# A change to a kernel

A Trainium2 kernel in Tile for eight cores. Each change is traced through the code before it is run; then its result is given, and at the end why.

## The inputs

From the reference program:

~~~python
D_MODEL = 1024
BATCH = 1
SEQ = 256
DEPTH = 1
ATTN_HEADS = 8
ATTN_HEAD_DIM = 64
ATTN_WIDTH = ATTN_HEADS * ATTN_HEAD_DIM
MOBA_BLOCK = 256
MOBA_TOP_K = 3
Q_BLOCK = 128
MLSTM_HEADS = 4
MLSTM_HEAD_DIM = 128
MLSTM_WIDTH = MLSTM_HEADS * MLSTM_HEAD_DIM
MLSTM_CHUNK = 128
CONV_WIDTH = 4
FFN_HIDDEN = -(-8 * D_MODEL // (3 * 256)) * 256
NORM_EPS = 1e-6
IN_SPLITS = (ATTN_WIDTH, ATTN_WIDTH, ATTN_WIDTH,
             MLSTM_WIDTH, MLSTM_WIDTH, MLSTM_WIDTH, MLSTM_WIDTH,
             MLSTM_HEADS, MLSTM_HEADS, D_MODEL, D_MODEL)
IN_WIDTH = sum(IN_SPLITS)
kernel_name = 'hybrid_moba_mlstm_swiglu'
_drawn_inputs = setup_float32
def setup_float32(seed: int = 0) -> dict:
    key = jax.random.key(0)
    ks = jax.random.split(key, 16)
    f32 = jnp.float32
    nrm = lambda k, shp: jax.random.normal(k, shp, f32)
    return {
        'x': nrm(ks[0], (BATCH, SEQ, D_MODEL)),
        'mix_norm_g': 1.0 + 0.02 * nrm(ks[1], (DEPTH, D_MODEL)),
        'w_in': nrm(ks[2], (DEPTH, D_MODEL, IN_WIDTH)) * D_MODEL ** -0.5,
        'conv_qk': nrm(ks[3], (DEPTH, CONV_WIDTH, 2 * MLSTM_WIDTH)) * CONV_WIDTH ** -0.5,
        'b_igate': 0.1 * nrm(ks[4], (DEPTH, MLSTM_HEADS)),
        'b_fgate': jnp.linspace(3.0, 6.0, MLSTM_HEADS, dtype=f32)[None, :] + 0.1 * nrm(ks[5], (DEPTH, MLSTM_HEADS)),
        'mlstm_norm_g': 1.0 + 0.02 * nrm(ks[6], (DEPTH, MLSTM_WIDTH)),
        'w_out_attn': nrm(ks[7], (DEPTH, ATTN_WIDTH, D_MODEL)) * ATTN_WIDTH ** -0.5,
        'w_out_mlstm': nrm(ks[8], (DEPTH, MLSTM_WIDTH, D_MODEL)) * MLSTM_WIDTH ** -0.5,
        'w_o': nrm(ks[9], (DEPTH, D_MODEL, D_MODEL)) * D_MODEL ** -0.5,
        'ffn_norm_g': 1.0 + 0.02 * nrm(ks[10], (DEPTH, D_MODEL)),
        'w_ffn_gate': nrm(ks[11], (DEPTH, D_MODEL, FFN_HIDDEN)) * D_MODEL ** -0.5,
        'w_ffn_up': nrm(ks[12], (DEPTH, D_MODEL, FFN_HIDDEN)) * D_MODEL ** -0.5,
        'w_ffn_down': nrm(ks[13], (DEPTH, FFN_HIDDEN, D_MODEL)) * FFN_HIDDEN ** -0.5,
        'final_norm_g': 1.0 + 0.02 * nrm(ks[14], (D_MODEL,)),
    }
def setup_float32(seed=0):
    import zlib
    import numpy as np
    out = dict(_drawn_inputs(seed))
    spreads = {}
    factors = {'mix_norm_g': 2.738,
     'b_igate': 64.0,
     'mlstm_norm_g': 5.43,
     'ffn_norm_g': 4.402,
     'final_norm_g': 8.265}
    for name, (base, spread) in spreads.items():
        noise = np.random.default_rng([zlib.crc32(name.encode()), seed]).standard_normal(out[name].shape)
        drawn = base * np.exp(spread * noise) if base else spread * noise
        out[name] = jnp.asarray(drawn.astype(out[name].dtype))
    for name, factor in factors.items():
        out[name] = (out[name] * factor).astype(out[name].dtype)
    return out
def setup_inputs():
    return {k: jnp.asarray(v).astype(jnp.bfloat16) for k, v in setup_float32(0).items()}
~~~

## The kernel

This version passes the check below.

~~~python
from concourse import bass, mybir
BF = mybir.dt.bfloat16
F32 = mybir.dt.float32
A = mybir.AluOpType
F = mybir.ActivationFunctionType
AX = mybir.AxisListType
ALL8 = ("core_a", "core_b", "hbm")
P = 128
NEG = -1.0e30
EPS = 1e-6
def input_shard_spec():
    return {
        "w_out_attn": (None, None, ALL8),
        "w_out_mlstm": (None, None, ALL8),
        "w_o": (None, None, ALL8),
        "w_ffn_gate": (None, None, ALL8),
        "w_ffn_up": (None, None, ALL8),
        "w_ffn_down": (None, ALL8, None),
    }
def kernel(tc, ins, outs):
    nc = tc.nc
    out = outs[0]
    x = ins["x"][0]
    w_in = ins["w_in"][0]
    sb = tc.sbuf_pool(name="sb", bufs=1)
    ps_cm = tc.psum_pool(name="ps", bufs=7)
    ph_cm = tc.psum_pool(name="ph", bufs=1)
    with sb as sb, ps_cm as ps, ph_cm as ph, tc.manual_schedule():
        def T(name, shape, dt=BF):
            return sb.tile(shape, dt, name=name)
        def PS(name):
            return ps.tile([P, 512], F32, name=name, tag="ps")
        mm = nc.tensor.matmul
        H = [slice(0, P), slice(P, 256)]
        def kp(ap):
            return ap.rearrange("(k p) n -> p k n", p=P)
        xt = [T(f"xt{i}", [P, 1024]) for i in range(2)]
        vecA, vecB, vecC = T("vecA", [8, P]), T("vecB", [4, 2, P]), T("vecC", [17, P])
        wif = T("wif", [P, 8, 8])
        bias_if = T("bias_if", [P, 8])
        nc.scalar.dma_start(out=vecA[:], in_=ins["mix_norm_g"][0].rearrange("(k p) -> k p", p=P))
        for i in range(2):
            nc.sync.dma_start(out=xt[i][:], in_=x[i * P:(i + 1) * P, :])
        nc.sync.dma_start(out=wif[:], in_=kp(w_in[:, 3584:3592]))
        nc.gpsimd.dma_start(out=bias_if[:, 0:4], in_=ins["b_igate"][0:1, :].broadcast_to([P, 4]))
        nc.gpsimd.dma_start(out=bias_if[:, 4:8], in_=ins["b_fgate"][0:1, :].broadcast_to([P, 4]))
        onesb = T("onesb", [P, 512])
        ident = T("ident", [P, P])
        identf = T("identf", [P, P], F32)
        onesf = T("onesf", [P, P], F32)
        eps_t = T("eps_t", [P, 1], F32)
        nhalf = T("nhalf", [P, 2], F32)
        nc.vector.memset(eps_t[:], EPS)
        nc.vector.memset(onesb[:], 1.0)
        nc.vector.memset(onesf[:], 1.0)
        nc.vector.memset(nhalf[:], -0.5)
        nc.gpsimd.affine_select(out=ident[:], in_=onesb[:, 0:P], compare_op=A.is_equal, fill=0.0, base=0,
                                pattern=[[-1, P]], channel_multiplier=1)
        nc.gpsimd.affine_select(out=identf[:], in_=onesf[:], compare_op=A.is_equal, fill=0.0, base=0,
                                pattern=[[-1, P]], channel_multiplier=1)
        wz = T("wz", [P, 1], F32)
        nc.scalar.activation(wz[:], eps_t[:], F.Softplus)
        def keep_warm(n):
            d = PS("warm")
            for _ in range(n):
                mm(d[:], lhsT=onesb[:, 0:P], rhs=onesb[:], start=True, stop=True)
        keep_warm(7)
        pid = nc.partition_id()
        hm = (pid >= 4)
        m_id = pid % 4
        head_off = pid * P + hm * 1024
        wq, wk = T("wq", [P, 8, P]), T("wk", [P, 8, P])
        wv, wo_ = T("wv", [P, 8, P]), T("wo_", [P, 8, P])
        wga, wgm = T("wga", [P, 8, P]), T("wgm", [P, 8, P])
        nc.sync.dma_start(out=wq[:], in_=kp(w_in[:, bass.ds(head_off, P)]))
        nc.sync.dma_start(out=vecB[:], in_=ins["conv_qk"][0].rearrange("j (c n) -> j c n", c=2)[:, :, bass.ds(m_id * P, P)])
        nc.sync.dma_start(out=wk[:], in_=kp(w_in[:, bass.ds(head_off + 512, P)]))
        nc.sync.dma_start(out=wv[:], in_=kp(w_in[:, bass.ds(head_off + 1024, P)]))
        nc.sync.dma_start(out=wo_[:], in_=kp(w_in[:, bass.ds(head_off + 1536, P)]))
        nc.sync.dma_start(out=vecC[0:8, :], in_=ins["ffn_norm_g"][0].rearrange("(k p) -> k p", p=P))
        nc.sync.dma_start(out=vecC[8:16, :], in_=ins["final_norm_g"].rearrange("(k p) -> k p", p=P))
        nc.sync.dma_start(out=vecC[16:17, :], in_=ins["mlstm_norm_g"][0:1, bass.ds(m_id * P, P)])
        nc.sync.dma_start(out=wga[:], in_=kp(w_in[:, bass.ds(pid * P + 3592, P)]))
        nc.sync.dma_start(out=wgm[:], in_=kp(w_in[:, bass.ds(pid * P + 4616, P)]))
        wao, wmo, woo = T("wao", [P, 4, P]), T("wmo", [P, 4, P]), T("woo", [P, 8, P])
        nc.sync.dma_start(out=wao[:], in_=kp(ins["w_out_attn"][0]))
        nc.sync.dma_start(out=wmo[:], in_=kp(ins["w_out_mlstm"][0]))
        nc.sync.dma_start(out=woo[:], in_=kp(ins["w_o"][0]))
        wfg = [T(f"wfg{j}", [P, 4, 384]) for j in range(2)]
        wfu = [T(f"wfu{j}", [P, 4, 352]) for j in range(2)]
        wfd = T("wfd", [P, 3, 1024])
        wd = ins["w_ffn_down"][0]
        def halves(nm, shape, dt=BF):
            return [T(f"{nm}{j}", shape, dt) for j in range(2)]
        y_my, y_all = halves("y_my", [P, P]), halves("y_all", [P, 8, P])
        mg_my, mg_all = halves("mg_my", [P, P]), halves("mg_all", [P, 8, P])
        h2_my, h2_all = halves("h2_my", [P, P]), T("h2_all", [P, 8, 256])
        x2_my, x2o = T("x2_my", [P, 256]), T("x2o", [P, 8, 32])
        sq_my, sq_all = halves("sq_my", [P, 1], F32), halves("sq_all", [P, 8, 1], F32)
        nb = (160, 96)
        pt_my = [T(f"pt_my{j}", [P, 8, nb[j]]) for j in range(2)]
        pt_all = [T(f"pt_all{j}", [P, 8, nb[j]]) for j in range(2)]
        fo_my, fo_all = T("fo_my", [P, 256]), T("fo_all", [P, 8, 256])
        h2_h = [h2_all[:, :, H[j]] for j in range(2)]
        shared = [t[:] for t in y_all + mg_all + [h2_all, x2o] + sq_all + pt_all + [fo_all]]
        with tc.collective(replica_groups=[list(range(8))], shared_outs=shared, sems=12) as cc:
            def send(k, dst, src):
                cc.remote_dma_broadcast_einops(dst, src, remote_sem=cc.sems[k], repeat="R p f -> S p R f")
            def recv(k, dst):
                cc.wait_inc(cc.sems[k], 16, acquire=[dst])
            def bc_rows(dst, cols, n=2):
                for i in range(n):
                    mm(dst[:, i * P:(i + 1) * P], lhsT=cols[:, i:i + 1].broadcast_to([P, P]), rhs=identf[:], start=True, stop=True)
            junk = T("junk", [P, 1024])
            ss1, rs1 = T("ss1", [P, 2], F32), T("rs1", [P, 2], F32)
            vA = T("vA", [P, 8], F32)
            hT = T("hT", [P, 8, 256])
            rbc = T("rbc", [P, 256], F32)
            pv = PS("pv")
            mm(pv[:, 0:8], lhsT=vecA[:], rhs=ident[0:8, 0:8], start=True, stop=True)
            nc.vector.tensor_copy(vA[:], pv[:, 0:8])
            for i in range(2):
                nc.scalar.activation(junk[:], xt[i][:], F.Square, accum_out=ss1[:, i:i + 1])
            for k in range(8):
                pt = PS("pt")
                for i in range(2):
                    mm(pt[:, i * P:(i + 1) * P], lhsT=xt[i][:, k * P:(k + 1) * P], rhs=ident[:], start=True, stop=True)
                if k in (4, 6, 7):
                    nc.scalar.activation(hT[:, k, :], pt[:, 0:256], F.Copy, scale=vA[:, k:k + 1])
                else:
                    nc.vector.tensor_scalar(hT[:, k, :], pt[:, 0:256], vA[:, k:k + 1], None, op0=A.mult)
            keep_warm(1)
            pgt = ph.tile([P, 512], F32, name="pgt")
            def proj_T(dst, w):
                for k in range(8):
                    mm(dst, lhsT=w[:, k, :], rhs=hT[:, k, :], start=(k == 0), stop=(k == 7))
            def proj_gates():
                proj_T(pgt[:, 0:256], wga)
                proj_T(pgt[:, 256:512], wgm)
            xres = T("xres", [P, 2, P])
            with tc.If(pid < 4) as cmp:
                bT = [T(f"bT{h}", [P, 384]) for h in range(2)]
                it = T("it", [P, 384])
                slt, sl2 = T("slt", [P, 8], F32), T("sl2", [P, 2], F32)
                nc.gpsimd.iota(it[:, 0:128], pattern=[[1, 128]], base=0, channel_multiplier=0, allow_small_or_imprecise_dtypes=True)
                nc.gpsimd.iota(it[:, 128:384], pattern=[[1, 256]], base=0, channel_multiplier=0, allow_small_or_imprecise_dtypes=True)
                for h in range(8):
                    nc.gpsimd.memset(slt[:, h:h + 1], 2.0 ** -(h + 1))
                nc.gpsimd.tensor_copy(sl2[:], slt[:, bass.ds(m_id * 2, 2)])
                nc.gpsimd.tensor_scalar(ss1[:], ss1[:], 1.0 / 1024, EPS, op0=A.mult, op1=A.add)
                nc.gpsimd.tensor_tensor(rs1[:], ss1[:], nhalf[:], op=A.pow)
                qz = [T(f"qz{h}", [P, 256]) for h in range(2)]
                vz = [T(f"vz{h}", [P, 2, P]) for h in range(2)]
                kT = T("kTa", [P, 256])
                for h in range(2):
                    nc.vector.memset(qz[h][:], 0.0)
                    nc.vector.memset(vz[h][:], 0.0)
                for h in range(2):
                    nc.vector.tensor_scalar(bT[h][:], it[:], sl2[:, h:h + 1], None, op0=A.mult)
                    for c in (0, 256):
                        nc.gpsimd.affine_select(out=bT[h][:, c:c + P], in_=bT[h][:, c:c + P], compare_op=A.is_ge, fill=NEG,
                                                base=0, pattern=[[-1, P]], channel_multiplier=1)
                for i in range(2):
                    nc.gpsimd.tensor_copy(xres[:, i, :], xt[i][:, bass.ds(pid * P, P)])
                prb, pq, pk, pvv = PS("prb"), PS("pq"), PS("pk"), PS("pvv")
                bc_rows(prb, rs1)
                proj_T(pq[:, 0:256], wq)
                proj_T(pk[:, 0:256], wk)
                nc.scalar.copy(rbc[:], prb[:, 0:256])
                nc.scalar.activation(wz[:], eps_t[:], F.Exp)
                for h in range(2):
                    r = slice(h * 64, h * 64 + 64)
                    nc.vector.scalar_tensor_tensor(qz[h][r, :], pq[r, 0:256], 0.125, rbc[r, :], op0=A.mult, op1=A.mult)
                nc.vector.tensor_tensor(kT[:], pk[:, 0:256], rbc[:], op=A.mult)
                S = [PS("S") for h in range(2)]
                for h in range(2):
                    mm(S[h][:, 0:384], lhsT=ident[:], rhs=bT[h][:], start=True, stop=False)
                    mm(S[h][:, 0:128], lhsT=qz[h][:, 0:128], rhs=kT[:, 0:128], start=False, stop=False)
                    mm(S[h][:, 128:384], lhsT=qz[h][:, 128:256], rhs=kT[:], start=False, stop=True)
                for i in range(2):
                    for k in range(8):
                        mm(pvv[:, H[i]], lhsT=hT[:, k, H[i]], rhs=wv[:, k, :], start=(k == 0), stop=(k == 7))
                nmx, sme, rse = T("nmx", [P, 4], F32), T("sme", [P, 4], F32), T("rse", [P, 4], F32)
                Pm = [T(f"Pm{h}", [P, 384]) for h in range(2)]
                PT = [T(f"PT{h}", [P, 384]) for h in range(2)]
                rng = (slice(0, 128), slice(128, 384))
                keep_warm(3)
                for c in range(4):
                    i, h = c // 2, c % 2
                    nc.vector.tensor_reduce(nmx[:, c:c + 1], S[h][:, rng[i]], axis=AX.X, op=A.max, negate=True)
                    nc.scalar.activation(Pm[h][:, rng[i]], S[h][:, rng[i]], F.Exp, bias=nmx[:, c:c + 1], accum_out=sme[:, c:c + 1])
                    if h:
                        for g in range(2):
                            nc.scalar.activation(vz[g][:, i, g * 64:g * 64 + 64], pvv[:, i * P + g * 64:i * P + g * 64 + 64],
                                                 F.Copy, scale=rs1[:, i:i + 1])
                pp = []
                for c in range(4):
                    i, h = c // 2, c % 2
                    nc.vector.reciprocal(rse[:, c:c + 1], sme[:, c:c + 1])
                    nc.vector.tensor_scalar(Pm[h][:, rng[i]], Pm[h][:, rng[i]], rse[:, c:c + 1], None, op0=A.mult)
                    if h == 0:
                        pp = [PS("pp"), PS("pp")]
                    for j in ((0,), (1, 2))[i]:
                        mm(pp[h][:, j * P:(j + 1) * P], lhsT=Pm[h][:, j * P:(j + 1) * P], rhs=ident[:], start=True, stop=True)
                    if h:
                        po = PS("po")
                        nc.vector.tensor_copy(PT[0][:, rng[i]], pp[0][:, rng[i]])
                        nc.scalar.copy(PT[1][:, rng[i]], pp[1][:, rng[i]])
                        n = 0
                        for g in range(2):
                            for j in range(i + 1):
                                mm(po[:, 0:128], lhsT=vz[g][:, j, :], rhs=PT[g][:, (i + j) * P:(i + j + 1) * P],
                                   start=(n == 0), stop=(n == 2 * i + 1))
                                n += 1
                        nc.vector.tensor_copy(y_my[i][:], po[:, 0:128])
                proj_gates()
            with cmp.Else():
                m = m_id
                tri = T("tri", [P, P], F32)
                maskT = T("maskT", [P, P], F32)
                zr, bif2 = T("zr", [P, 256], F32), T("bif2", [P, 2], F32)
                wif2 = T("wif2", [P, 8, 2])
                pre = [T(f"pre{n}", [P, 259]) for n in range(2)]
                va = T("va", [P, 2, 132])
                dq = [T(f"dq{j}", [P, P]) for j in range(4)]
                dk = [T(f"dk{j}", [P, P]) for j in range(4)]
                vB = T("vB", [P, 8], F32)
                nrs, hrs1 = T("nrs", [P, 2], F32), T("hrs1", [P, 2], F32)
                pvb, pg, prb, pq = PS("pvb"), PS("pg"), PS("prb"), PS("pq")
                for c in range(2):
                    mm(pvb[:, 4 * c:4 * c + 4], lhsT=vecB[:, c, :], rhs=ident[0:4, 0:4], start=True, stop=True)
                nc.vector.tensor_copy(vB[:], pvb[:, 0:8])
                nc.gpsimd.affine_select(out=tri[:], in_=onesf[:], compare_op=A.is_ge, fill=0.0, base=0,
                                        pattern=[[1, P]], channel_multiplier=-1)
                nc.gpsimd.memset(zr[:], 0.0)
                for i in range(2):
                    nc.gpsimd.memset(pre[i][:, 0:3], 0.0)
                nc.gpsimd.memset(va[:, :, 128:129], 1.0)
                nc.gpsimd.tensor_scalar(ss1[:], ss1[:], 1.0 / 1024, EPS, op0=A.mult, op1=A.add)
                nc.gpsimd.tensor_tensor(rs1[:], ss1[:], nhalf[:], op=A.pow)
                for j in range(2):
                    nc.gpsimd.tensor_copy(wif2[:, :, j:j + 1], wif[:, :, bass.ds(m + 4 * j, 1)])
                nc.gpsimd.tensor_copy(bif2[:, 0:1], bias_if[:, bass.ds(m, 1)])
                nc.gpsimd.tensor_scalar(bif2[:, 1:2], bias_if[:, bass.ds(m + 4, 1)], -1.0, None, op0=A.mult)
                nc.gpsimd.tensor_scalar(nrs[:], rs1[:], -1.0, None, op0=A.mult)
                nc.gpsimd.tensor_scalar(hrs1[:], rs1[:], 0.5, None, op0=A.mult)
                for j in range(4):
                    nc.gpsimd.tensor_scalar(dk[j][:], ident[:], vB[:, 4 + j:5 + j], None, op0=A.mult)
                nc.gpsimd.tensor_scalar(maskT[:], tri[:], 1.0, 1.0e30, op0=A.subtract, op1=A.mult)
                for i in range(2):
                    nc.gpsimd.tensor_copy(xres[:, i, :], xt[i][:, bass.ds(pid * P, P)])
                for i in range(2):
                    for k in range(8):
                        mm(pg[:, 2 * i:2 * i + 2], lhsT=hT[:, k, H[i]], rhs=wif2[:, k, :], start=(k == 0), stop=(k == 7))
                bc_rows(prb, rs1)
                proj_T(pq[:, 0:256], wq)
                ic, sp = T("ic", [P, 2], F32), T("sp", [P, 2], F32)
                for i in range(2):
                    nc.scalar.activation(sp[:, i:i + 1], pg[:, 2 * i + 1:2 * i + 2], F.Softplus, bias=bif2[:, 1:2], scale=nrs[:, i:i + 1])
                nc.scalar.activation(wz[:], eps_t[:], F.Exp)
                for i in range(2):
                    nc.vector.tensor_scalar(ic[:, i:i + 1], pg[:, 2 * i:2 * i + 1], rs1[:, i:i + 1], bif2[:, 0:1], op0=A.mult, op1=A.add)
                nc.vector.tensor_copy(rbc[:], prb[:, 0:256])
                for j in range(2):
                    nc.vector.tensor_scalar(dq[j][:], ident[:], vB[:, j:j + 1], None, op0=A.mult)
                for j in range(2, 4):
                    nc.vector.tensor_scalar(dq[j][:], ident[:], vB[:, j:j + 1], None, op0=A.mult)
                pF, pk, pa = PS("pF"), PS("pk"), PS("pa")
                mm(pF[:, 0:2], lhsT=tri[:], rhs=sp[:], start=True, stop=False)
                mm(pF[:, 1:2], lhsT=onesf[:], rhs=sp[:, 0:1], start=False, stop=True)
                ac, na, Fc = T("ac", [P, 2], F32), T("na", [P, 2], F32), T("Fc", [P, 2], F32)
                nc.vector.scalar_tensor_tensor(na[:], ic[:], -1.0, pF[:, 0:2], op0=A.mult, op1=A.subtract)
                nc.vector.tensor_tensor(pre[0][:, 3:259], pq[:, 0:256], rbc[:], op=A.mult)
                nc.vector.tensor_tensor(ac[:], ic[:], pF[:, 0:2], op=A.add)
                nc.vector.tensor_copy(Fc[:], pF[:, 0:2])
                proj_T(pk[:, 0:256], wk)
                bc_rows(pa, na)
                pc = [PS("pc") for n in range(2)]
                for j in range(4):
                    mm(pc[0][:, 0:256], lhsT=dq[j][:], rhs=pre[0][:, j:j + 256], start=(j == 0), stop=(j == 3))
                nc.vector.tensor_tensor(pre[1][:, 3:259], pk[:, 0:256], rbc[:], op=A.mult)
                nM = T("nM", [P, 256], F32)
                nc.vector.tensor_tensor_scan(nM[:], zr[:], pa[:, 0:256], 0.0, op0=A.add, op1=A.min)
                for j in range(4):
                    mm(pc[1][:, 0:256], lhsT=dk[j][:], rhs=pre[1][:, j:j + 256], start=(j == 0), stop=(j == 3))
                th = [T(f"th{n}", [P, 256], F32) for n in range(2)]
                q2, k2 = T("zq", [P, 256]), T("zk", [P, 256])
                for n in range(2):
                    nc.scalar.activation(th[n][:], pc[n][:, 0:256], F.Tanh, scale=0.5)
                    nc.vector.scalar_tensor_tensor((q2, k2)[n][:], th[n][:], 1.0, pc[n][:, 0:256], op0=A.add, op1=A.mult)
                W, em = T("W", [P, 384], F32), T("em", [P, 384], F32)
                nc.gpsimd.tensor_tensor(em[:, 0:128], nM[:, 0:128], maskT[:], op=A.add)
                nc.gpsimd.tensor_tensor(em[:, 256:384], nM[:, 128:256], maskT[:], op=A.add)
                nc.scalar.activation(W[:, 0:128], em[:, 0:128], F.Exp, bias=ac[:, 0:1])
                nc.scalar.activation(W[:, 128:256], nM[:, 128:256], F.Exp, bias=ac[:, 0:1])
                nc.scalar.activation(W[:, 256:384], em[:, 256:384], F.Exp, bias=ac[:, 1:2])
                pvo, psc, pm = [PS("pvv")], PS("psc"), PS("pm")
                tho = T("tho", [P, 2, P], F32)
                for i in range(2):
                    for k in range(8):
                        mm(pvo[0][:, H[i]], lhsT=hT[:, k, H[i]], rhs=wv[:, k, :], start=(k == 0), stop=(k == 7))
                vN = T("vN", [P, 1], F32)
                Pt, e2 = T("Pt", [P, 384]), T("e2", [P, 2], F32)
                pn = [PS("pn") for i in range(2)]
                poo = [PS("poo") for i in range(2)]
                mm(psc[:, 0:256], lhsT=k2[:, 0:128], rhs=q2[:], start=True, stop=True)
                mm(psc[:, 256:384], lhsT=k2[:, 128:256], rhs=q2[:, 128:256], start=True, stop=True)
                def proj_o(i):
                    for k in range(8):
                        mm(poo[i][:, 0:128], lhsT=hT[:, k, H[i]], rhs=wo_[:, k, :], start=(k == 0), stop=(k == 7))
                for i in range(2):
                    nc.scalar.activation(va[:, i, 0:128], pvo[0][:, H[i]], F.Copy, scale=rs1[:, i:i + 1])
                nc.vector.scalar_tensor_tensor(Pt[:, 0:128], psc[:, 0:128], 0.25 * 128 ** -0.5, W[:, 0:128], op0=A.mult, op1=A.mult)
                nc.vector.scalar_tensor_tensor(Pt[:, 128:384], psc[:, 128:384], 0.25 * 128 ** -0.5, W[:, 128:384], op0=A.mult, op1=A.mult)
                proj_o(0)
                mm(pm[:, 4:5], lhsT=vecC[:], rhs=ident[0:17, 16:17], start=True, stop=True)
                for i in range(2):
                    mm(pm[:, i:i + 1], lhsT=nM[0:1, H[i]], rhs=onesf[0:1, 0:1], start=True, stop=True)
                nc.scalar.activation(tho[:, 0, :], poo[0][:, 0:128], F.Tanh, scale=hrs1[:, 0:1])
                mm(pn[0][:, 0:129], lhsT=Pt[:, 0:128], rhs=va[:, 0, 0:129], start=True, stop=True)
                nc.vector.tensor_tensor(e2[:], pm[:, 0:2], Fc[:], op=A.add)
                nc.vector.tensor_scalar(e2[:], e2[:], 40.0, None, op0=A.min)
                nc.vector.tensor_copy(vN[:], pm[:, 4:5])
                proj_o(1)
                nc.scalar.activation(tho[:, 1, :], poo[1][:, 0:128], F.Tanh, scale=hrs1[:, 1:2])
                mm(pn[1][:, 0:129], lhsT=Pt[:, 128:256], rhs=va[:, 0, 0:129], start=True, stop=False)
                mm(pn[1][:, 0:129], lhsT=Pt[:, 256:384], rhs=va[:, 1, 0:129], start=False, stop=True)
                proj_gates()
                us = T("us", [P, 2, P], F32)
                bst, bag = T("bst", [P, 2, 6], F32), T("bag", [P, 2, 2], F32)
                d2, sq, hn = T("d2", [P, 2], F32), T("sqm", [P, 2], F32), T("hn", [P, 2, P])
                nc.scalar.activation(e2[:], e2[:], F.Exp, scale=2.0)
                nc.gpsimd.tensor_scalar(e2[:], e2[:], 4 * EPS, None, op0=A.mult)
                for i in range(2):
                    nc.vector.scalar_tensor_tensor(us[:, i, :], tho[:, i, :], 1.0, pn[i][:, 0:128], op0=A.add, op1=A.mult)
                    nc.scalar.activation(d2[:, i:i + 1], pn[i][:, 128:129], F.Square, scale=2.0 * EPS ** 0.5)
                    nc.vector.bn_stats(out=bst[:, i, :], in_=us[:, i, :])
                nc.vector.tensor_tensor(d2[:], d2[:], e2[:], op=A.max)
                for i in range(2):
                    nc.vector.bn_aggr(out=bag[:, i, :], in_=bst[:, i, :])
                nc.vector.tensor_tensor(sq[:], bag[:, :, 1], d2[:], op=A.add)
                nc.gpsimd.tensor_tensor(sq[:], sq[:], nhalf[:], op=A.pow)
                keep_warm(3)
                for i in range(2):
                    pyt = PS("pyt")
                    nc.vector.tensor_scalar(hn[:, i, :], us[:, i, :], bag[:, i, 0:1], sq[:, i:i + 1], op0=A.subtract, op1=A.mult)
                    mm(pyt[:, 0:128], lhsT=hn[:, i, :], rhs=ident[:], start=True, stop=True)
                    if i:
                        nc.vector.tensor_scalar(y_my[i][:], pyt[:, 0:128], vN[:], None, op0=A.mult)
                    else:
                        nc.scalar.activation(y_my[i][:], pyt[:, 0:128], F.Copy, scale=vN[:])
            def load_after(dst, mark, src):
                nc.gpsimd.tensor_copy(dst[0:1, 0, 0:1], mark)
                nc.sync.dma_start(out=dst[:, :, 0:352], in_=src)
            wg_in, wu_in = kp(ins["w_ffn_gate"][0]), kp(ins["w_ffn_up"][0])
            for j in range(2):
                send(j, y_all[j][:], y_my[j][:])
            load_after(wfg[0], y_my[1][0:1, 0:1], wg_in[:, 0:4, :])
            tg = T("tg", [P, 512], F32)
            xrT = T("xrT", [P, 256], F32)
            vC = T("vC", [P, 16], F32)
            gF = T("gF", [P, 8, 32], F32)
            for c in range(2):
                w = slice(c * 256, c * 256 + 256)
                nc.vector.tensor_tensor(tg[:, w], pgt[:, w], rbc[:], op=A.mult)
                nc.scalar.activation(tg[:, w], tg[:, w], F.Tanh, scale=0.5)
            pxr = PS("pxr")
            for i in range(2):
                mm(pxr[:, H[i]], lhsT=xres[:, i, :], rhs=ident[:], start=True, stop=True)
            mm(pxr[:, 256:272], lhsT=vecC[0:16, :], rhs=ident[0:16, 0:16], start=True, stop=True)
            for j in range(2):
                nc.vector.memset(wfg[j][:, :, 352:384], 0.0)
            keep_warm(3)
            ta, tm = T("ta", [P, 256], F32), T("tm", [P, 256], F32)
            pA, pM = [PS("pA") for h in range(2)], [PS("pM") for h in range(2)]
            for h in range(2):
                recv(h, y_all[h][:])
                for k in range(4):
                    mm(pA[h][:, 0:128], lhsT=wao[:, k, :], rhs=y_all[h][:, k, :], start=(k == 0), stop=(k == 3))
                for k in range(4):
                    mm(pM[h][:, 0:128], lhsT=wmo[:, k, :], rhs=y_all[h][:, 4 + k, :], start=(k == 0), stop=(k == 3))
            def half_a(h):
                nc.vector.scalar_tensor_tensor(ta[:, H[h]], tg[:, h * P:h * P + P], 1.0, pA[h][:, 0:128], op0=A.add, op1=A.mult)
            def half_m(h):
                nc.vector.scalar_tensor_tensor(tm[:, H[h]], tg[:, 256 + h * P:384 + h * P], 1.0, pM[h][:, 0:128], op0=A.add, op1=A.mult)
            def half_s(h):
                nc.vector.tensor_tensor(mg_my[h][:], ta[:, H[h]], tm[:, H[h]], op=A.add)
                send(2 + h, mg_all[h][:], mg_my[h][:])
            half_a(0)
            half_m(0)
            half_a(1)
            half_s(0)
            half_m(1)
            half_s(1)
            load_after(wfg[1], mg_my[1][0:1, 0:1], wg_in[:, 4:8, :])
            nc.vector.tensor_copy(vC[:], pxr[:, 256:272])
            nc.scalar.copy(xrT[:], pxr[:, 0:256])
            nc.vector.tensor_copy(gF[:], vC[:, 8:16].unsqueeze(2).broadcast_to([P, 8, 32]))
            g2h = T("g2h", [P, 2], F32)
            xrg = T("xrg", [P, 256], F32)
            nc.vector.tensor_copy(g2h[:, 0:1], vC[:, bass.ds(pid, 1)])
            nc.vector.tensor_scalar(g2h[:, 1:2], vC[:, bass.ds(pid, 1)], 0.5, None, op0=A.mult)
            nc.vector.tensor_scalar(xrg[:], pxr[:, 0:256], g2h[:, 0:1], None, op0=A.mult)
            keep_warm(3)
            x2s = T("x2s", [P, 256])
            px = [PS("px") for h in range(2)]
            pss = PS("pss")
            for h in range(2):
                recv(2 + h, mg_all[h][:])
                for k in range(8):
                    mm(px[h][:, 0:128], lhsT=woo[:, k, :], rhs=mg_all[h][:, k, :], start=(k == 0), stop=(k == 7))
                nc.vector.scalar_tensor_tensor(h2_my[h][:], px[h][:, 0:128], g2h[:, 1:2], xrg[:, H[h]], op0=A.mult, op1=A.add)
                send(4 + h, h2_h[h], h2_my[h][:])
                nc.vector.scalar_tensor_tensor(x2_my[:, H[h]], px[h][:, 0:128], 0.5, xrT[:, H[h]], op0=A.mult, op1=A.add)
                nc.scalar.activation(x2s[:, H[h]], x2_my[:, H[h]], F.Square)
                keep_warm(2 - h)
            for h in range(2):
                mm(pss[:, h:h + 1], lhsT=x2s[:, H[h]], rhs=onesb[:, 0:1], start=True, stop=True)
                keep_warm(1)
            for h in range(2):
                nc.vector.tensor_copy(sq_my[h][:], pss[:, h:h + 1])
                send(6 + h, sq_all[h][:], sq_my[h][:])
            for j in range(2):
                load_after(wfu[j], sq_my[1][0:1, 0:1], wu_in[:, 4 * j:4 * j + 4, :])
            cc.remote_dma_broadcast_einops(x2o[:], x2_my[:].rearrange("p (s t) -> p s t", s=8), remote_sem=cc.sems[11],
                                           rearrange="R p S f -> S p R f")
            nc.gpsimd.tensor_copy(wfd[0:1, 0, 0:1], sq_my[1][0:1, 0:1])
            nc.sync.dma_start(out=wfd[:, 0:2, :], in_=kp(wd[0:256, :]))
            nc.sync.dma_start(out=wfd[0:96, 2, :], in_=wd[256:352, :])
            s2, rs2 = T("s2", [P, 2], F32), T("rs2", [P, 2], F32)
            r2 = T("r2", [P, 256], F32)
            zg, zt, zh = T("zg", [P, 3, 256], F32), T("zt", [P, 3, 256], F32), T("zh", [P, 3, 256], F32)
            hid = T("hid", [P, 3, 256])
            pr2 = ph.tile([P, 512], F32, name="pgt")
            sz = [128, 128, 96]
            pG = [PS("pG") for h in range(2)]
            pU = [PS("pU") for mt in range(3)]
            def gate_part(h, q):
                for k in range(4):
                    for mt in range(3):
                        mm(pG[h][:, mt * P:(mt + 1) * P], lhsT=wfg[q][:, k, mt * P:(mt + 1) * P], rhs=h2_all[:, 4 * q + k, H[h]],
                           start=(q == 0 and k == 0 and mt == 0), stop=(q == 1 and k == 3 and mt == 2))
            def up_part(mt, q):
                n = sz[mt]
                for k in range(4):
                    mm(pU[mt][0:n, 0:256], lhsT=wfu[q][:, k, mt * P:mt * P + n], rhs=h2_all[:, 4 * q + k, :],
                       start=(q == 0 and k == 0), stop=(q == 1 and k == 3))
            for h in range(2):
                c = slice(h, h + 1)
                recv(4 + h, h2_h[h])
                recv(6 + h, sq_all[h][:])
                nc.vector.tensor_reduce(s2[:, c], sq_all[h][:, :, 0], axis=AX.X, op=A.add)
                nc.vector.tensor_scalar(s2[:, c], s2[:, c], 1.0 / 1024, EPS, op0=A.mult, op1=A.add)
                nc.gpsimd.tensor_tensor(rs2[:, c], s2[:, c], nhalf[:, 0:1], op=A.pow)
                gate_part(h, 0)
            rb = [r2[:, H[h]].unsqueeze(1).broadcast_to([P, 3, P]) for h in range(2)]
            for h in range(2):
                c = slice(h, h + 1)
                mm(pr2[:, H[h]], lhsT=rs2[:, c].broadcast_to([P, P]), rhs=identf[:], start=True, stop=True)
                nc.scalar.copy(r2[:, H[h]], pr2[:, H[h]])
                gate_part(h, 1)
            for h in range(2):
                nc.vector.tensor_tensor(zg[:, :, H[h]], pG[h][:, 0:384].rearrange("p (m t) -> p m t", m=3), rb[h], op=A.mult)
                nc.scalar.activation(zt[:, :, H[h]], zg[:, :, H[h]], F.Tanh, scale=0.5)
                nc.gpsimd.tensor_tensor(zh[:, :, H[h]], zg[:, :, H[h]], rb[h], op=A.mult)
            for h in range(2):
                nc.vector.scalar_tensor_tensor(zg[:, :, H[h]], zt[:, :, H[h]], 1.0, zh[:, :, H[h]], op0=A.add, op1=A.mult)
            nc.scalar.activation(wz[:], eps_t[:], F.Sqrt)
            for mt in range(3):
                up_part(mt, 0)
            for mt in range(3):
                n = sz[mt]
                up_part(mt, 1)
                nc.vector.tensor_tensor(hid[0:n, mt, :], zg[0:n, mt, :], pU[mt][0:n, 0:256], op=A.mult)
            banks = [(0, 1), (2, 3), (4, 5), (6,), (7,)]
            pd = [PS(f"pd{b}") for b in range(5)]
            def down(b, kt):
                n = sz[kt]
                for c, blk in enumerate(banks[b]):
                    mm(pd[b][:, c * 256:(c + 1) * 256], lhsT=wfd[0:n, kt, blk * P:(blk + 1) * P], rhs=hid[0:n, kt, :],
                       start=(kt == 0 and c == 0), stop=(kt == 2 and c == len(banks[b]) - 1))
            def evac(eng, b, blks):
                j = int(blks[0] >= 5)
                o, c = blks[0] - 5 * j, banks[b].index(blks[0])
                n = len(blks)
                dst = pt_my[j][:].rearrange("p s (b t) -> p b s t", t=32)[:, o:o + n]
                src = pd[b][:, c * 256:(c + n) * 256].rearrange("p (b s t) -> p b s t", b=n, s=8)
                if eng is nc.scalar:
                    eng.activation(dst, src, F.Copy, scale=0.5)
                else:
                    eng.tensor_scalar(dst, src, 0.5, None, op0=A.mult)
            def a2a(j):
                cc.remote_dma_broadcast_einops(pt_all[j][:], pt_my[j][:], remote_sem=cc.sems[8 + j], rearrange="R p S f -> S p R f")
            for kt in range(2):
                for b in range(2):
                    down(b, kt)
            down(0, 2)
            evac(nc.scalar, 0, (0, 1))
            down(1, 2)
            evac(nc.vector, 1, (2, 3))
            for kt in range(3):
                down(2, kt)
            evac(nc.scalar, 2, (4,))
            evac(nc.vector, 2, (5,))
            a2a(0)
            for b in (3, 4):
                for kt in range(3):
                    down(b, kt)
                evac((nc.scalar, nc.vector)[b - 3], b, banks[b])
            a2a(1)
            recv(11, x2o[:])
            sqf, fg = T("sqf", [P, 256]), T("fg", [P, 256])
            rt3, rs3 = T("rt3", [P, 1], F32), T("rs3", [P, 1], F32)
            p4 = [PS("p4") for j in range(2)]
            p5 = PS("p5")
            p6 = [PS("p6") for j in range(2)]
            b0 = T("b0", [P, 1], F32)
            bl = (range(0, 5), range(5, 8))
            keep_warm(4)
            for j in range(2):
                mm(p4[j][:, 0:nb[j]], lhsT=ident[:], rhs=x2o[:, bl[j][0]:bl[j][-1] + 1, :], start=True, stop=False)
            for j in range(2):
                w = slice(bl[j][0] * 32, bl[j][-1] * 32 + 32)
                recv(8 + j, pt_all[j][:])
                for k in range(8):
                    mm(p4[j][:, 0:nb[j]], lhsT=ident[:], rhs=pt_all[j][:, k, :], start=False, stop=(k == 7))
                nc.scalar.activation(sqf[:, w], p4[j][:, 0:nb[j]], F.Square)
                nc.vector.tensor_tensor(fg[:, w], p4[j][:, 0:nb[j]], gF[:, bl[j][0]:bl[j][-1] + 1, :].rearrange("p b t -> p (b t)"), op=A.mult)
                for g in range(4):
                    for b in bl[j]:
                        mm(p5[g * 32:(g + 1) * 32, j:j + 1], lhsT=sqf[:, b * 32:(b + 1) * 32], rhs=onesb[:, 0:1],
                           start=(b == bl[j][0]), stop=(b == bl[j][-1]), tile_position=(0, g * 32))
                if j == 0:
                    nc.vector.tensor_scalar(b0[:], p5[:, 0:1], 1.0 / 1024, EPS, op0=A.mult, op1=A.add)
            for b in range(8):
                g, i = b // 2, b % 2
                mm(p6[i][g * 32:(g + 1) * 32, 0:P], lhsT=fg[:, b * 32:(b + 1) * 32], rhs=ident[:], start=True, stop=True,
                   tile_position=(0, g * 32))
            nc.scalar.activation(rt3[:], p5[:, 1:2], F.Sqrt, bias=b0[:], scale=1.0 / 1024)
            nc.vector.reciprocal(rs3[:], rt3[:])
            nc.vector.tensor_scalar(fo_my[:, 0:128], p6[0][:, 0:128], rs3[:], None, op0=A.mult)
            nc.scalar.activation(fo_my[:, 128:256], p6[1][:, 0:128], F.Copy, scale=rs3[:])
            send(10, fo_all[:], fo_my[:])
            recv(10, fo_all[:])
            for g in range(4):
                eng = (nc.sync, nc.scalar)[g % 2]
                eng.dma_start(out=out[0, :, g * 256:(g + 1) * 256].rearrange("(r p) c -> p r c", p=32),
                              in_=fo_all[g * 32:(g + 1) * 32, :, :])
~~~

## The check

Each version is built for the chip and then run in the instruction-level simulator with its race detector on. The run must end, and the outputs must be finite and agree with the reference within bounds. A version can fail by a data race, a semaphore race, a deadlock, NaN or inf, wrong values, a read of memory that it has not written, or a refusal by the build. The simulator fills memory that was never written with NaN and refuses most reads of bytes that still belong to an earlier tile. Tile gives a tile its slot at its first write; tiles of one tag take their slots in the order in which the code first writes them, while other ready work may be reordered; a deadlock over slots is found when the kernel is built. The race detector takes semaphore waits and drains, with what follows from them, as order. Queue order serves between TensorE's matmuls and transposes, except in the row-tile case below; on another engine it does not order a compute instruction's write after an earlier compute instruction's read, whatever the distance. It also counts as data races, when nothing orders them, two engines on one PSUM bank and 32-partition quadrant, reads included; two matmuls from different row tiles of one tiling mode into one bank and quadrant; and two Pool instructions in which different Q7 cores both read or both write the same 16 partitions, the cores being counted from each operand's start partition. A wait on an engine's compute instruction covers its earlier compute instructions. Most reads of SBUF or PSUM bytes last written under another tensor's name are refused, padding included.

## Change 1, to the kernel above

~~~diff
--- before.py
+++ after.py
@@ -1,4 +1,5 @@
 from concourse import bass, mybir
+from concourse.libnrt import PhysicalAddress, get_dma_mask_from_physical, logical_to_physical_core_id
 BF = mybir.dt.bfloat16
 F32 = mybir.dt.float32
 A = mybir.AluOpType
@@ -540,8 +541,18 @@
             nc.vector.reciprocal(rs3[:], rt3[:])
             nc.vector.tensor_scalar(fo_my[:, 0:128], p6[0][:, 0:128], rs3[:], None, op0=A.mult)
             nc.scalar.activation(fo_my[:, 128:256], p6[1][:, 0:128], F.Copy, scale=rs3[:])
-            send(10, fo_all[:], fo_my[:])
-            recv(10, fo_all[:])
+            for arm in tc.SwitchCoreId([mybir.EngineType.Pool], n=128):
+                rank = arm.logical % 8
+                phys = logical_to_physical_core_id(arm.logical - rank)
+                pa = PhysicalAddress.from_phys(phys)
+                full = get_dma_mask_from_physical(arm.pa.phys, phys)
+                mask = sum(1 << b for b in [b for b in range(16) if full >> b & 1][:8])
+                cc.remote_dma_fused([bass.RemoteDMATransfer(
+                    dma_engine_mask=mask, srcs=[fo_my[:]],
+                    dsts=[bass.Dst(fo_all[:, rank, :], rid=pa.rid, pnc=pa.pnc, write_sem=cc.sems[10].sem)],
+                    alu_op=bass.HOSTGEN_ALU_COPY)])
+                if rank == 0:
+                    cc.wait_inc(cc.sems[10], 64, acquire=[fo_all[:]])
             for g in range(4):
                 eng = (nc.sync, nc.scalar)[g % 2]
                 eng.dma_start(out=out[0, :, g * 256:(g + 1) * 256].rearrange("(r p) c -> p r c", p=32),
~~~

### Trace

1. Hunks, in order.
   - Hunk 1 imports `PhysicalAddress`, `get_dma_mask_from_physical` and `logical_to_physical_core_id`. No buffer is touched.
   - Hunk 2 removes `send(10, fo_all[:], fo_my[:])` and `recv(10, fo_all[:])`. In their place is a `tc.SwitchCoreId` over 128 arms on Pool. Each arm issues one `remote_dma_fused` from `fo_my` [128, 256] into `fo_all[:, rank, :]` with `cc.sems[10]`. Only arms with `rank == 0` wait, for 64.
   - Unchanged after it are the four output DMAs, which read `fo_all[g * 32:(g + 1) * 32, :, :]` on `nc.sync` and `nc.scalar`. No PSUM bank, pool tag or tile size changes.

2. The removed lines. `send` used `repeat="R p f -> S p R f"`: every sender R delivered its `fo_my` to every receiver S at index R. After it, each of the eight cores held all eight slots of `fo_all`. `recv` waited for 16 on every core and acquired `fo_all`. The removal therefore takes away two things on every core: the eight writes into that core's `fo_all`, and the wait that covered them.

3. Destination of the new transfer, by hand for a group starting at logical 0.
   - Logical 0: rank 0, target `logical_to_physical_core_id(0)`, slot 0, itself.
   - Logical 3: rank 3, target `logical_to_physical_core_id(0)`, slot 3 on core 0.
   - Logical 7: rank 7, target core 0, slot 7 on core 0.
   - In a later group, logical 13 has rank 5 and targets logical 8.
   So eight senders write eight distinct slots, all on the group's rank 0. `pa` is built from that target, so `rid` and `pnc` never name ranks 1 to 7.

4. Shapes: `fo_my[:]` is [128, 256] in bf16 and `fo_all[:, rank, :]` is [128, 256] in bf16. The bytes agree, with 512 bytes per partition and offset `rank * 512`. The largest slot ends at 8 * 512 = 4096 bytes, the end of the row of `fo_all`. No access leaves the tile.

5. Does 64 match what arrives? The mask keeps the first 8 set bits of `full`. The Trainium skill's DMA page says that each participating engine's last descriptor adds one to the semaphore once that engine's data has landed. If the fused transfer adds one per masked engine, 8 engines times 8 senders gives 64. The old constant fits the same count: 16 engines spread over 8 receivers is 2 per receiver per sender, and 8 senders give 16. What `get_dma_mask_from_physical` returns is not printed. With at least 8 bits set for every pair, the wait at 64 is met only when all eight slots have landed. A smaller mask would stop rank 0, but no printed line shows one.

6. Could another increment meet that wait? Index 10 of `cc.sems` was used only by the removed pair. The others are 0 to 7 for the `send` calls, 8 and 9 for `a2a`, and 11 for `x2o`, so all twelve are distinct. On ranks 1 to 7 nothing increments index 10 and nothing waits on it. No semaphore race appears.

7. Source order. `fo_my[:, 0:128]` is written on Vector and `fo_my[:, 128:256]` on Scalar. `srcs=[fo_my[:]]` names the whole tile, so dependency tracking puts both writes before the transfer. Nothing later writes `fo_my`, so a late remote read of it meets no overwrite.

8. Early arrival on rank 0. A fast sender can write slot 5 before rank 0 reaches its own arm. `fo_all` is in `shared` and no line on rank 0 writes or reads it before. The name is unique in a pool with `bufs=1`, so no earlier tile's bytes are at stake. On rank 0 the wait names `acquire=[fo_all[:]]`, and the output DMAs come after it.

9. Output on ranks 1 to 7. The loop `for g in range(4)` stands outside the switch and carries no condition on `pid`. Rank 3 therefore also executes `eng.dma_start(out=out[0, :, ...], in_=fo_all[g * 32:(g + 1) * 32, :, :])`. Who wrote rank 3's `fo_all`? Its own transfer went to rank 0 by step 3, the transfers of ranks 0 to 2 and 4 to 7 went there too, and the earlier broadcast is gone. No memset of `fo_all` exists anywhere. All 128 partitions by 4096 bytes of it are unwritten on rank 3, and the same holds for ranks 1, 2, 4, 5, 6 and 7.

10. What that read yields. Never-written memory holds NaN in the simulator. The DMA copies the bytes, so `out` on seven of the eight cores becomes NaN over all 256 by 1024 elements. It is not a refusal for another tile's bytes, since no earlier tile held that space under this pool. Could a missing wait let these cores pass? No wait would help, because no data is ever sent to them. The one closing circumstance would be a check that examines rank 0's `out` alone. `input_shard_spec` covers inputs only, and the passing code filled `out` in full on every core.

11. Remaining place: output values on rank 0. Slot r holds tokens r*32 to r*32+31, and `"(r p) c -> p r c"` with p=32 places them as before. Rank 0's result stays right if the count in step 5 holds.

12. Weighing. The fault of steps 9 and 10 is certain on every schedule: seven cores store an unwritten `fo_all`. Its visible form is NaN in the output, with the unwritten read as its cause. The mask count is only a possible hang. A pass would need the outputs of ranks 1 to 7 to be ignored, with the wait at 64 as the line closing the riskiest access on rank 0. The forecast is a failure by NaN in the output.

Verdict before the run: it produces NaN or inf (chance of passing: 35 in 100).

### Result

The version read memory that it had not written, or went out of bounds.

~~~text
concourse.bass_interp.WorkerFailure: Worker process crashed during simulation: 3 (exit code 1), 5 (exit code 1), 6 (exit code 1), 7 (exit code 1), 8 (exit code 1)
Worker 3 raised RuntimeError: Attempt to read data for sbuf tensor fo_all_196 (id: 56) accessed memory that's uninitialized
(The other workers' errors are in this exception's `raised`, and on stderr.)
~~~

## Why change 1 failed

Another version passed the same check. Against the failing version:

~~~diff
--- before.py
+++ after.py
@@ -103,6 +103,7 @@
         pt_all = [T(f"pt_all{j}", [P, 8, nb[j]]) for j in range(2)]
         fo_my, fo_all = T("fo_my", [P, 256]), T("fo_all", [P, 8, 256])
         h2_h = [h2_all[:, :, H[j]] for j in range(2)]
+        nc.vector.memset(fo_all[:], 0.0)
         shared = [t[:] for t in y_all + mg_all + [h2_all, x2o] + sq_all + pt_all + [fo_all]]
         with tc.collective(replica_groups=[list(range(8))], shared_outs=shared, sems=12) as cc:
             def send(k, dst, src):
~~~

The removed `send(10, fo_all[:], fo_my[:])` pushed every core's tile into all eight cores. The replacement sends only to `logical_to_physical_core_id(arm.logical - rank)`, the group's first core, at `fo_all[:, rank, :]`. The loop `for g in range(4)` stands outside the switch, so every core still stores `fo_all[g * 32:(g + 1) * 32, :, :]`. On ranks 1 to 7 no line writes `fo_all`, 8 * 256 * 2 = 4096 bytes in each of 128 partitions. The message refuses a read of `fo_all_196`; the reader is likely the output DMA, the only printed reader. Five of the eight workers are named, and the message maps none of them to a rank.

The rule comes from the message: here the read of never-written SBUF is refused. The added `nc.vector.memset(fo_all[:], 0.0)` runs on every core before the collective and defines those bytes. It silences the check on ranks 1 to 7, which by the code then store zeros; they still receive no data. Since that version passes, the check likely judges the first core's `out`.

On a chip (not run) these reads would copy leftover bytes to those cores' `out` and leave rank 0's data path alone, so likely only the checker objects.

The trace in hindsight. The cause was right, though the form of the failure was missed. Step 9 decided it, with step 3's targets.

Step 10, "so `out` on seven of the eight cores becomes NaN", is false: the read itself was refused, before anything was copied. Step 12 repeats it in "a failure by NaN in the output".

Step 6, "on ranks 1 to 7 nothing increments index 10 and nothing waits on it", is false: the join pads those arms up to 64, and the reads after it wait for 64. That gives order and no data. Step 1's "Only arms with `rank == 0` wait" fails for the same reason: those arms alone announce the count, but the reads after the join wait for it on every core.

Step 5's hang rested on an unprinted mask; the passing version, which keeps 64, shows in simulation that the count arrives. Step 10's doubt whether only rank 0's `out` is examined is likely settled too: zeros elsewhere passed. Its claim that such a check would be "the one closing circumstance" is false, because the refused read ends the run whichever `out` is judged.

To carry over. When a broadcast is narrowed to a send to one core, list every unconditional read of the destination on the other cores and find who still writes those bytes there; a wait padded at the join orders the read but writes nothing.
